# A change to a kernel

A Trainium2 kernel in raw Bass. Each change is traced through the code before it is run; then its result is given, and at the end why.

## The inputs

From the reference program:

~~~python
D_MODEL = 1024
BATCH = 1
SEQ = 256
DEPTH = 2
HEAD_DIM = 64
ATT_HEADS = D_MODEL // 128
ATT_WIDTH = ATT_HEADS * HEAD_DIM
DILATED_CONFIGS = ((128, 1), (512, 4), (2048, 16))
BLOCK = 128
ROPE_THETA = 10000.0
RWKV_HEAD = 64
RWKV_HEADS = D_MODEL // 128
RWKV_WIDTH = RWKV_HEADS * RWKV_HEAD
DECAY_LORA = 64
AAA_LORA = 64
GATE_LORA = 128
RWKV_COLS = 3 * RWKV_WIDTH + DECAY_LORA + AAA_LORA + GATE_LORA
GMLP_CHUNK = 128
GMLP_GROUPS = 8
GMLP_WIDTH = D_MODEL // 2
GMLP_GROUP_DIM = GMLP_WIDTH // GMLP_GROUPS
N_BRANCH = 3
IN_COLS = 3 * ATT_WIDTH + RWKV_COLS + 2 * GMLP_WIDTH + N_BRANCH * D_MODEL
D_FF = 2816
CONV_WIDTH = 3
RMS_EPS = 1e-6
LN_EPS = 1e-5
GN_EPS = 64e-5
NSA_HEADS = 8
NSA_GROUPS = 2
NSA_HPG = NSA_HEADS // NSA_GROUPS
NSA_DH = 64
CMP_BLOCK = 32
CMP_STRIDE = 16
CMP_HIDDEN = 256
SEL_BLOCK = 64
SEL_TOPN = 16
WINDOW = 512
Q_BLOCK = 64
GLA_HEADS = 4
GLA_DK = 128
GLA_DV = 256
GLA_RANK = 16
GLA_TAU = 16.0
GLA_CHUNK = 64
REL_BUCKETS = 32
EPS = 1e-6
def setup_inputs(seed=0):
    out = dict(first_inputs(seed))
    for name, value in second_inputs(seed + 1).items():
        if name != "x":
            out[name + "_2"] = value
    return out
def setup_inputs(seed=0):
    import zlib
    import numpy as np
    out = dict(_drawn_inputs(seed))
    spreads = {}
    factors = {'rwkv_w_up': 5.965,
     'rwkv_a0': 7.378,
     'rwkv_k_k': 4.948,
     'rwkv_k_a': 3.848,
     'rwkv_gn_w': 6.13,
     'rwkv_gn_b': 8.0,
     'gmlp_ln_g': 8.0,
     'gmlp_ln_b': 44.264,
     'gmlp_b_s': 4.614,
     'ffn_conv_b': 6.586,
     'cmp_pos_k_2': 4.334,
     'gla_a_b_2': 2.988}
    for name, (base, spread) in spreads.items():
        noise = np.random.default_rng([zlib.crc32(name.encode()), seed]).standard_normal(out[name].shape)
        drawn = base * np.exp(spread * noise) if base else spread * noise
        out[name] = __import__('jax').numpy.asarray(drawn.astype(out[name].dtype))
    for name, factor in factors.items():
        out[name] = (out[name] * factor).astype(out[name].dtype)
    return out
~~~

## The kernel

This version passes the check below. Parts that the changes do not touch are left out, as marked.

~~~python
from contextlib import ExitStack, contextmanager
import numpy as np
import concourse.bass as bass
from concourse import mybir
ALU = mybir.AluOpType
ACT = mybir.ActivationFunctionType
AX = mybir.AxisListType
F32 = mybir.dt.float32
F32R = mybir.dt.float32r
P = 128
TOK = 256
NT = TOK // P
# ... lines 13 to 17 left out
WIDTH = HEADS * DH
NB = WIDTH // P
D_FF = 2816
NF = D_FF // P
RWKV_COLS = 3 * WIDTH + 64 + 64 + 128
NZ = RWKV_COLS // P
# ... lines 24 to 38 left out
GH, GV = 4, 256
NG = GH * GV // P
CONSTS = ["ident", "blockones", "ones", "strict_up", "incl_up", "strict_lo"] + [f"level{i}" for i in range(6)] + ["lower0", "upper"]
def shape_constants():
# ... lines 43 to 45 left out
    m = {"ident": r == c, "blockones": (r // DH) == (c // DH), "ones": np.ones((P, P), bool),
# ... lines 47 to 72 left out
        self.sem, self.base = sem, 0
    def at(self, n):
        return self.base + n
class Steps(Signal):
# ... lines 77 to 79 left out
    def did(self, ins):
        ins.then_inc(self.sem, 1)
        self.base += 1
        return ins
    def settle(self, eng):
        eng.wait_ge(self.sem, self.moving + self.base)
# ... lines 86 to 91 left out
    steps.moving = it * per
    yield
    assert steps.base - start == per, (steps.base - start, per)
    steps.moving = 0
def repeat(eng, n, unroll, step, peel=0, steps=None, per=0):
# ... lines 97 to 100 left out
    if turns >= 2:
        with eng.Fori(0, turns) as it:
# ... lines 103 to 110 left out
class Program:
# ... lines 112 to 123 left out
    def flag(self, name):
        if name not in self.flags:
            self.flags[name] = Signal(self.sem(name))
        return self.flags[name]
    def all_flags(self):
        return [self.pe_steps, self.act_steps, self.dve_steps, self.pool_steps] + self.slot_landed + list(self.flags.values())
# ... lines 130 to 137 left out
def phase_end(block, k):
    k.phase += 1
    arrived = k.flag("phase_arrived")
    def meet(eng):
        eng.drain().then_inc(arrived.sem, 1)
        eng.wait_ge(arrived.sem, 4 * k.phase)
    @block.tensor
    def _(pe):
        meet(pe)
    @block.scalar
    def _(act):
        meet(act)
    @block.vector
    def _(dve):
        meet(dve)
    @block.gpsimd
    def _(pool):
        meet(pool)
# ... lines 156 to 174 left out
def split_low(eng, k, n, parity):
# ... lines 176 to 178 left out
    eng.wait_ge(k.flag("split_high").sem, n + 1)
    eng.tensor_tensor(k.low[slot][:], k.slots[slot][:], k.high[slot][:].bitcast(F32),
                      ALU.subtract).then_inc(k.flag("split_low").sem, 1)
# ... lines 182 to 190 left out
def bank_wait(eng, k, i, evac):
    for name in ("act_evac", "dve_evac"):
        s = k.flag(name)
        if name in evac:
            v = s.base + i - 1
            if not isinstance(i, int) or v > 0:
                eng.wait_ge(s.sem, v)
        elif isinstance(i, int) and i == 0 and s.base > 0:
            eng.wait_ge(s.sem, s.base)
def product(block, k, kind, width, groups, ktiles=KD, moving=None, stationary=None,
# ... lines 201 to 229 left out
    def program(eng, fn, s, split, st, per_steps):
        def read_out(i, j):
            eng.wait_ge(used.sem, i * per + (first + per))
            fn(i, j, k.pair[(group0 + j) % 2]).then_inc(s.sem, 1)
        def step(i, j):
            for h in range(per):
                if split:
                    split(eng, k, i * per + (first + h + 1), first + j * per + h + 1)
                if fn and h == 0 and j >= 1:
                    read_out(i - 1, j - 1)
        repeat(eng, groups, unroll, step, peel=max(peel, 1), steps=st, per=per_steps)
# ... lines 241 to 244 left out
    def _(eng):
        program(eng, act, k.flag("act_evac"), split_high, None, 0)
    @block.vector
    def _(eng):
        if dve or low == "vector":
            program(eng, dve, k.flag("dve_evac"), split_low if low == "vector" else None, k.dve_steps, dve_per)
    @block.gpsimd
    def _(eng):
        if low == "gpsimd":
            program(eng, None, None, split_low, None, 0)
# ... lines 255 to 258 left out
def ffn_order(pairs, downs):
    out = list(pairs[0])
    for i in range(1, len(pairs)):
        out += list(pairs[i]) + [downs[i - 1]]
    return out + [downs[-1]]
def ffn(block, k, add, conv=None):
# ... lines 265 to 326 left out
    def _(dve):
        def step(i, j):
# ... lines 329 to 332 left out
            if conv:
# ... lines 334 to 339 left out
                for s in (1, 2):
                    k.dve_steps.settle(dve)
# ... lines 342 to 352 left out
            k.dve_steps.settle(dve)
# ... lines 354 to 356 left out
            k.dve_steps.settle(dve)
            v.tensor_tensor(k.hid_low[:, j % 2, :], y, k.hid_high[:, j % 2, :].bitcast(F32), ALU.subtract
# ... lines 359 to 369 left out
def turn(block, k, src, ntiles, dst=None):
# ... lines 371 to 376 left out
    bank = lambda n: k.bank[4 + n][:, :].rearrange("p (b t) -> p b t", b=4)
    @block.tensor
    def _(pe):
        for n, (t, b) in enumerate(batches):
            for i in range(4):
                c = (4 * b + i) * P
                ins = nc.tensor.transpose(k.bank[4 + n][:, i * P:(i + 1) * P], src[:, t, c:c + P], k.c("ident"))
            ins.then_inc(turned.sem, 1)
    @block.scalar
    def _(act):
        for n, (t, b) in enumerate(batches):
            if dst is None:
                act.wait_ge(turned.sem, turned.at(n + 1))
                nc.scalar.copy(part(k.h_high, t, b), bank(n)).then_inc(high.sem, 1)
            elif n % 2 == 0:
                act.wait_ge(turned.sem, turned.at(n + 1))
                nc.scalar.copy(part(dst, t, b), bank(n))
    @block.vector
    def _(dve):
        for n, (t, b) in enumerate(batches):
            if dst is None:
                dve.wait_ge(high.sem, high.at(n + 1))
                nc.vector.tensor_tensor(part(k.h_low, t, b), bank(n), part(k.h_high, t, b).bitcast(F32), ALU.subtract)
            elif n % 2 == 1:
                dve.wait_ge(turned.sem, turned.at(n + 1))
                nc.vector.tensor_copy(part(dst, t, b), bank(n))
    turned.base += len(batches)
    if dst is None:
        high.base += len(batches)
def operand(block, k, src, half, free):
# ... lines 407 to 409 left out
    def _(act):
        act.wait_ge(used.sem, free)
        k.nc.scalar.copy(part(k.h_high), src).then_inc(high.sem, 1)
    @block.vector
    def _(dve):
        dve.wait_ge(high.sem, high.at(1))
        k.nc.vector.tensor_tensor(part(k.h_low), src, part(k.h_high).bitcast(F32), ALU.subtract).then_inc(low.sem, 1)
    @block.tensor
    def _(pe):
        pe.wait_ge(low.sem, low.at(1))
    high.base += 1
    low.base += 1
def rms_norm(block, k, gain, shift=None, eps=RMS_EPS, after=None):
# ... lines 423 to 425 left out
    def _(act):
# ... lines 427 to 430 left out
        nc.scalar.activation(k.stat[:, 4:6], k.stat[:, 2:4], ACT.Sqrt).then_inc(rooted.sem, 1)
# ... lines 432 to 434 left out
    def _(dve):
# ... lines 436 to 438 left out
        k.dve_steps.did(nc.vector.reciprocal(k.stat[:, 6:8], k.stat[:, 4:6]))
        k.dve_steps.settle(dve)
# ... lines 441 to 443 left out
        if shift is not None:
            k.dve_steps.settle(dve)
            for t in range(NT):
                k.dve_steps.did(nc.vector.tensor_tensor(k.xn[:, t, :], k.xn[:, t, :], shift, ALU.add))
# ... lines 448 to 452 left out
        self.tile, self.size, self.at = tile, size, 0
# ... lines 454 to 463 left out
def attention(block, k, qkv, yT):
# ... lines 465 to 472 left out
    S = a.take(HEADS, NT, TOK)
# ... lines 474 to 479 left out
    def rotate(op, steps, eng, t):
        src = qkv[:, t, 0:2 * WIDTH].rearrange("p (h x d) -> p x h d", h=16, x=2)
        dst = rot[:, t, :].rearrange("p (h x d) -> p x h d", h=16, x=2)
        cos = k.cos[:, t, :].unsqueeze(1).to_broadcast([P, 16, 32])
        sin = k.sin[:, t, :].unsqueeze(1).to_broadcast([P, 16, 32])
        for x, second in ((0, ALU.subtract), (1, ALU.add)):
            steps.did(op(part[:, t, 0], src[:, x], cos, ALU.mult))
            steps.did(op(part[:, t, 1], src[:, 1 - x], sin, ALU.mult))
            steps.settle(eng)
            steps.did(op(dst[:, x], part[:, t, 0], part[:, t, 1], second))
            steps.settle(eng)
    @block.vector
    def _(dve):
        rotate(nc.vector.tensor_tensor, k.dve_steps, dve, 0)
    @block.gpsimd
    def _(pool):
        rotate(nc.gpsimd.tensor_tensor, k.pool_steps, pool, 1)
# ... lines 497 to 508 left out
    def out(act, b):
        act.wait_ge(mixed.sem, mixed.at(2 * b + 2))
        nc.scalar.copy(yT[:, b, :], k.bank[4 + b % 2][:, 0:TOK]).then_inc(yread.sem, 1)
    @block.tensor
    def _(pe):
# ... lines 514 to 519 left out
        for h in range(HEADS):
# ... lines 521 to 523 left out
            for i, (t, s) in enumerate(((0, 0), (1, 0), (1, 1))):
                ins = nc.tensor.transpose(k.bank[6 + h % 2][:, i * P:(i + 1) * P], S[:, h, t, s * P:(s + 1) * P],
                                          k.c("ident"))
# ... lines 527 to 531 left out
    def _(dve):
# ... lines 533 to 551 left out
        k.dve_steps.settle(dve)
        nc.vector.reciprocal(rec[:, 0:16], tot[:, 0:16]).then_inc(rec_ready.sem, 1)
# ... lines 554 to 564 left out
    def _(act):
# ... lines 566 to 572 left out
                n = (t + 1) * P
                ins = nc.scalar.activation(S[:, h, t, 0:n], S[:, h, t, 0:n], ACT.Copy,
                                           scale=rec[:, 2 * h + t:2 * h + t + 1])
            ins.then_inc(scaled[0].sem, 1)
        for h in range(0, HEADS, 2):
            act.wait_ge(pturned.sem, pturned.at(h + 1))
            nc.scalar.copy(PT[:, h, :], k.bank[6 + h % 2][:, 0:384]).then_inc(pread[0].sem, 1)
            if h >= 2:
                out(act, h // 2 - 1)
        out(act, NB - 1)
    for s, n in ((scored, 16), (took, 16), (maxed, 16), (powered, 16), (rec_ready, 1), (scaled[0], 4), (scaled[1], 4),
                 (pturned, 8), (pread[0], 4), (pread[1], 4), (mixed, 8), (yread, 4)):
# ... lines 585 to 607 stand in the diff
    LEVELS = range(1, 6)
    wide8 = lambda x: x.rearrange("p (h t) -> p h t", h=HEADS)
    L, AK, RB, RK, Z, X, T = (k.arena.tile[:, k.gram_at + n * D:k.gram_at + (n + 1) * D] for n in range(7))
    AV = k.xn[:, 0, 0:WIDTH]
    over = lambda m, n=HEADS: k.c(m).unsqueeze(1).to_broadcast([P, n, P])
    head = lambda h: slice(64 * (h % 2), 64 * (h % 2) + 64)
    hp = lambda h: slice(((h % 2) * NB + h // 2) * P, ((h % 2) * NB + h // 2 + 1) * P)
    hv = lambda h: slice(h * DH, (h + 1) * DH)
    side = lambda x: slice(x * 512, (x + 1) * 512)
    heads = lambda x: range(x, HEADS, 2)
    grams, masked = k.flag("grams_done"), k.flag("grams_masked")
    lz, t_ready, second, z_added = (k.flag(n) for n in ("lz_done", "t_ready", "z_products", "z_added"))
# ... lines 620 to 627 left out
    def _(pe):
        for t in range(NT):
            tt = slice(t * P, (t + 1) * P)
            A_ = lambda h: AR[head(h), h // 2, 0, tt]
            R_ = lambda h: AR[head(h), h // 2, 1, tt]
            B_ = lambda h: BT[head(h), h // 2, tt]
            K_ = lambda h: KT[head(h), h // 2, tt]
# ... lines 635 to 648 left out
            for n, level in enumerate(LEVELS):
# ... lines 650 to 665 left out
                if level == 5:
                    for h in range(HEADS):
                        ins = nc_matmul(k, k.bank[7][:, hv(h)], AK[:, hp(h)], Vtok[:, t, hv(h)], True, True)
                    ins.then_inc(av.sem, 1)
            pe.wait_ge(z_added.sem, z_added.at(t * 10 + 10))
            for c in chunks(t):
# ... lines 672 to 674 left out
                for h in range(HEADS):
                    ins = nc_matmul(k, k.bank[h % 2][rows, (h // 2) * DH:(h // 2 + 1) * DH],
                                    AR[head(h), h // 2, 0, tokens(c)], now[head(h), h // 2, :], True, True)
                ins.then_inc(as_done.sem, 1)
                for h in range(HEADS):
                    ins = nc_matmul(k, k.bank[5][head(h), (h // 2) * 64:(h // 2) * 64 + 64], Ktok[rows, t, hv(h)],
                                    Vtok[rows, t, hv(h)], True, True)
# ... lines 682 to 689 left out
                for h in range(HEADS):
                    ins = nc_matmul(k, k.bank[6][head(h), (h // 2) * 64:(h // 2) * 64 + 64], now[head(h), h // 2, :],
                                    AR[head(h), h // 2, 1, tokens(c)], True, True)
                ins.then_inc(rs_done.sem, 1)
                pe.wait_ge(u_ready.sem, u_ready.at(c + 1))
                for h in range(HEADS):
                    ins = nc_matmul(k, k.bank[4][head(h), (h // 2) * 64:(h // 2) * 64 + 64], Btok[rows, t, hv(h)],
                                    U[rows, hv(h)], True, True)
                ins.then_inc(bu_done.sem, 1)
            for h in range(HEADS):
                o = k.bank[7][head(h), (h // 2) * P:(h // 2 + 1) * P]
                nc_matmul(k, o, U[:, hv(h)], RB[:, hp(h)], True, False)
                ins = nc_matmul(k, o, Vtok[:, t, hv(h)], RK[:, hp(h)], False, True)
            ins.then_inc(inner_done.sem, 1)
    @block.vector
    def _(dve):
        for t in range(NT):
# ... lines 707 to 711 left out
            steps.settle(dve)
            v.tensor_tensor(wide8(Z), wide8(Z), over("ident"), ALU.add)
            v.tensor_tensor(wide8(X), wide8(X), over("ident"), ALU.add).then_inc(masked.sem, 1)
            for n, dst, m in ((3, AK, "strict_up"), (4, RB, "incl_up")):
                dve.wait_ge(grams.sem, grams.at(5 * t + n))
                v.tensor_tensor(wide8(dst), wide8(big[n - 1]), over(m), ALU.mult)
# ... lines 718 to 732 left out
            for c in chunks(t):
# ... lines 734 to 743 left out
                steps.settle(dve)
# ... lines 745 to 748 left out
                steps.settle(dve)
# ... lines 750 to 753 left out
            yt = flat4(y)[:, :, t * P:(t + 1) * P]
            dve.wait_ge(rs_read.sem, rs_read.at(2 * t + 2))
            dve.wait_ge(inner_done.sem, inner_done.at(t + 1))
            v.tensor_tensor(yt, yt, flat4(k.bank[7]), ALU.add).then_inc(inner_read.sem, 1)
    @block.scalar
    def _(act):
        for t in range(NT):
            act.wait_ge(av.sem, av.at(t + 1))
            nc.scalar.copy(AV, k.bank[7]).then_inc(av_read.sem, 1)
            for c in chunks(t):
                act.wait_ge(rs_done.sem, rs_done.at(c + 1))
                nc.scalar.copy(flat4(y)[:, :, tokens(c)], k.bank[6][:, 0:256].rearrange("p (b t) -> p b t", b=NB)
# ... lines 766 to 769 left out
        s.base += NT * n
def rwkv(block, k, zT, wide, scratch, keep, yT):
    nc, v = k.nc, k.nc.vector
    steps = k.dve_steps
    AR, BT, KT, g, bonus, Btok, Ktok, Vtok, y, S, W, U, ends = keep
    T2, T3, T4, small = scratch
    T0, T1, T5 = (flat4(x) for x in (k.xn[:, 0, :], k.xn[:, 1, :], y))
    T2, T3, T4 = flat4(T2), flat4(T3), flat4(T4)
    T0f = k.xn[:, 0, :]
    diff = k.arena.tile[:, k.tok_at:k.tok_at + NZ * TOK].rearrange("p (b t) -> p b t", t=TOK)
    R, K, V = zT[:, 0:4, :], zT[:, 4:8, :], zT[:, 8:12, :]
    th, sgx = small[:, 0:TOK], small[:, TOK:2 * TOK]
    lora, g_up = wide[:, 0:WIDTH], wide[:, WIDTH:2 * WIDTH]
# ... lines 783 to 809 stand in the diff
            nc_matmul(k, o, k.c("ones")[0:1, :], k.w0[0:1, :], False, True)
# ... lines 811 to 816 stand in the diff
        nc.scalar.activation(T0f, big[0], ACT.Sigmoid)
        for b in range(NB):
            nc.scalar.activation(T1[:, b, :], four(1)[:, b, :], ACT.Sigmoid, bias=blk("a0", b))
    @block.vector
    def _(dve):
        v.tensor_copy(g, big[2])
        for b in range(NB):
            steps.did(v.tensor_scalar(T5[:, b, :], K[:, b, :], blk("k_k", b), None, ALU.mult))
    phase_end(block, k)
    @block.tensor
    def _(pe):
        for n, m in ((0, "incl_up"), (1, "strict_up")):
            for b in range(NB):
                for t in range(NT):
                    nc_matmul(k, four(n)[:, b, t * P:(t + 1) * P], T0f[:, t * WIDTH + b * P:t * WIDTH + (b + 1) * P],
                              k.c(m), True, True)
    @block.vector
    def _(dve):
        v.tensor_tensor(diff[:, 0:4, :], T5, T5, ALU.mult)
        for b in range(NB):
            steps.did(v.tensor_scalar(diff[:, 4 + b, :], T1[:, b, :], -1.0, blk("k_a", b), ALU.add, ALU.mult))
        steps.settle(dve)
        v.scalar_tensor_tensor(K, diff[:, 4:8, :], 1.0, K, ALU.add, ALU.mult)
    phase_end(block, k)
    @block.tensor
    def _(pe):
        for half in range(2):
            nc_matmul(k, big[2][:, half * 512:(half + 1) * 512], k.c("blockones"),
                      diff[:, 2 * half:2 * half + 2, :].rearrange("p b t -> p (b t)"), True, True)
    @block.scalar
    def _(act):
        nc.scalar.activation(T2, four(0), ACT.Exp, scale=-DECAY)
        nc.scalar.activation(T3, four(0), ACT.Exp, scale=DECAY)
        nc.scalar.activation(T4, four(1), ACT.Exp, scale=-DECAY)
    @block.vector
    def _(dve):
        steps.did(v.tensor_tensor(T0, R, K, ALU.mult))
        steps.settle(dve)
        for b in range(NB):
            v.tensor_scalar(T0[:, b, :], T0[:, b, :], blk("r_k", b), None, ALU.mult)
    phase_end(block, k)
    @block.tensor
    def _(pe):
        for half in range(2):
            nc_matmul(k, big[3][:, half * 512:(half + 1) * 512], k.c("blockones"), T0f[:, half * 512:(half + 1) * 512],
# ... lines 862 to 893 stand in the diff
    def head_sum(x):
        @block.tensor
        def _(pe):
            for half in range(2):
                nc_matmul(k, big[0][:, half * 512:(half + 1) * 512], k.c("blockones"), x[:, half * 512:(half + 1) * 512],
                          True, True)
        phase_end(block, k)
    head_sum(y)
    @block.vector
    def _(dve):
        steps.did(v.scalar_tensor_tensor(y, big[0], -1.0 / DH, y, ALU.mult, ALU.add))
        steps.settle(dve)
        v.tensor_tensor(T0f, y, y, ALU.mult)
# ... lines 907 to 909 left out
    def _(dve):
        v.tensor_scalar(T0f, big[0], 1.0 / DH, GN_EPS, ALU.mult, ALU.add)
    phase_end(block, k)
    @block.scalar
    def _(act):
        nc.scalar.activation(T0f, T0f, ACT.Sqrt)
    phase_end(block, k)
    @block.vector
    def _(dve):
        steps.did(v.reciprocal(T0f, T0f))
        steps.settle(dve)
        steps.did(v.tensor_tensor(y, y, T0f, ALU.mult))
        steps.settle(dve)
        for b in range(NB):
            steps.did(v.tensor_scalar(flat4(y)[:, b, :], flat4(y)[:, b, :], blk("gn_w", b), blk("gn_b", b), ALU.mult, ALU.add))
        steps.settle(dve)
        steps.did(v.tensor_tensor(y, y, bonus, ALU.add))
        steps.settle(dve)
        v.tensor_tensor(yT, flat4(y), flat4(g), ALU.mult)
    phase_end(block, k)
def flat4(x):
    return x.rearrange("p (b t) -> p b t", b=NB)
def gmlp(block, k, uv, w_s, yT):
    nc, v = k.nc, k.nc.vector
    steps = k.dve_steps
# ... lines 935 to 937 left out
    def _(pool):
        nc.gpsimd.tensor_tensor(w_s.rearrange("p (g i) -> p g i", g=HEADS), w_s.rearrange("p (g i) -> p g i", g=HEADS),
                                k.c("upper").unsqueeze(1).to_broadcast([P, HEADS, P]), ALU.mult)
    @block.vector
    def _(dve):
        for t in range(NT):
            steps.did(v.tensor_reduce(k.stat[:, t:t + 1], vv(t), AX.X, ALU.add))
        steps.settle(dve)
        steps.did(v.tensor_scalar(k.stat[:, 2:4], k.stat[:, 0:2], -1.0 / WIDTH, None, ALU.mult))
        steps.settle(dve)
# ... lines 948 to 951 left out
    def _(act):
        for t in range(NT):
            nc.scalar.activation(k.xn[:, t, 0:WIDTH], vv(t), ACT.Square, accum_out=k.stat[:, t:t + 1])
    phase_end(block, k)
    @block.vector
    def _(dve):
        v.tensor_scalar(k.stat[:, 2:4], k.stat[:, 0:2], 1.0 / WIDTH, LN_EPS, ALU.mult, ALU.add)
    phase_end(block, k)
    @block.scalar
    def _(act):
        nc.scalar.activation(k.stat[:, 4:6], k.stat[:, 2:4], ACT.Sqrt)
    phase_end(block, k)
    @block.vector
    def _(dve):
        steps.did(v.reciprocal(k.stat[:, 6:8], k.stat[:, 4:6]))
        steps.settle(dve)
        for t in range(NT):
            steps.did(v.scalar_tensor_tensor(vv(t), vv(t), k.stat[:, 6 + t:7 + t], ln_g, ALU.mult, ALU.mult))
        steps.settle(dve)
# ... lines 971 to 974 left out
    def _(pe):
        for t in range(NT):
            for g in range(HEADS):
                nc_matmul(k, k.bank[4 + t][:, g * 64:(g + 1) * 64], w_s[:, g * P:(g + 1) * P],
                          uv[:, t, WIDTH + g * 64:WIDTH + (g + 1) * 64], True, True)
    phase_end(block, k)
    @block.vector
    def _(dve):
        for t in range(NT):
            for g in range(HEADS):
                u = uv[:, t, g * 64:(g + 1) * 64]
                v.scalar_tensor_tensor(u, k.bank[4 + t][:, g * 64:(g + 1) * 64], k.col["b_s"][:, g:g + 1], u, ALU.add,
# ... lines 987 to 990 left out
def chunk_arrays():
# ... lines 992 to 998 left out
    def ffn(a, g, d):
        return ffn_order(list(zip(channel(a), channel(g))), [tiles(d[r:r + 2 * P]) for r in range(0, D_FF, 2 * P)])
# ... lines 1001 to 1008 left out
FIRST_COLS = {"c": KD, "mu": NZ, "a0": NB, "k_k": NB, "k_a": NB, "r_k": NB, "gn_w": NB, "gn_b": NB,
              "conv_w": 3 * NF, "conv_b": NF, "b_s": HEADS}
FIRST_WIDE = {"lora": WIDTH, "g_up": WIDTH, "w_s": HEADS * P}
def first_small(v, l):
    col = lambda a: a.reshape(-1, P).T
    cols = [col(v["c"][0]), col(v["rwkv_mu"][l]), col(v["rwkv_a0"][l]), col(v["rwkv_k_k"][l]), col(v["rwkv_k_a"][l]),
            col(v["rwkv_r_k"][l].reshape(-1)), col(v["rwkv_gn_w"][l]), col(v["rwkv_gn_b"][l]),
            col(v["ffn_conv_w"][l].reshape(-1)), col(v["ffn_conv_b"][l]), v["gmlp_b_s"][l].T]
# ... lines 1017 to 1022 left out
    out, at = {}, 0
# ... lines 1024 to 1027 left out
def modulation(block, k, weights, cact, rowb, ring, sums):
# ... lines 1029 to 1034 left out
    def _(sp):
        for n in range(groups * KD):
            if n >= ADA_SLOTS:
                sp.wait_ge(used.sem, n + 1 - ADA_SLOTS)
            sp.dma_start(ring[n % ADA_SLOTS], weights[n]).then_inc(landed[n % ADA_SLOTS].sem, 16)
    @block.vector
    def _(dve):
        dve.wait_ge(c_ready.sem, c_ready.at(1))
        for n in range(groups * KD):
# ... lines 1044 to 1046 left out
            if kt == 0:
# ... lines 1048 to 1053 left out
                k.dve_steps.settle(dve)
# ... lines 1055 to 1070 left out
    def copy_out(act, g):
        act.wait_ge(summed.sem, first_sum + g + 1)
        for half in range(2):
            at = g * SLOT + half * D
            ins = nc.scalar.copy(mod_flat(k)[:, at:at + D], both(g)[half])
        ins.then_inc(copied.sem, 1)
    @block.scalar
    def _(act):
        for g in range(groups - 1):
            copy_out(act, g)
    @block.vector
    def _(dve):
        dve.wait_ge(copied.sem, copied.at(1))
# ... lines 1084 to 1090 left out
def first_layer(block, k, A, l):
    nc = k.nc
    a = k.arena
    a.at = 0
# ... lines 1095 to 1105 left out
    def _(act):
        act.dma_start(k.cols1[:], row("cols1").rearrange("a p n -> (a p) n")).then_inc(k.flag("cols_landed").sem, 16)
        for dst, src in ((rowb[0:1, :], row("rows1")[:, 0:6 * D]), (k.w0[0:1, :], row("rows1")[:, 6 * D:6 * D + WIDTH]),
                         (spread, row("spread1")[:, 0:2 * D].partition_broadcast(P).rearrange("p a n -> p (a n)"))):
            act.dma_start(dst, src).then_inc(small.sem, 16)
        act.wait_ge(k.flag("cols_landed").sem, 16)
        nc.scalar.activation(cact, k.col["c"], ACT.Silu).then_inc(k.flag("c_ready").sem, 1)
# ... lines 1113 to 1116 left out
    def scale_gain(scale, n):
        @block.vector
        def _(dve):
            k.dve_steps.did(nc.vector.scalar_tensor_tensor(mod[:, scale, :], mod[:, scale, :], 1.0,
                                                           spread[:, n * D:(n + 1) * D], ALU.add, ALU.mult))
            k.dve_steps.settle(dve)
# ... lines 1123 to 1126 left out
    def _(act):
        split_high(act, k, 0, 0)
    @block.vector
    def _(dve):
        split_low(dve, k, 0, 0)
    turn(block, k, k.xn, KD)
    phase_end(block, k)
    a.at = body
    att = a.take(NT, 3 * WIDTH)
    product(block, k, "token", 512, 3, stationary=tok,
            act=lambda i, j, ps: nc.scalar.copy(att[:, 0, i * 512:(i + 1) * 512], ps[:, 0, :]),
# ... lines 1138 to 1141 left out
    a.at = body
    AR = mod[:, 0:2, :].rearrange("p m n -> p (m n)").rearrange("p (b x t) -> p b x t", b=NB, x=2)
    BT, KT = a.take(NB, TOK), a.take(NB, TOK)
    g, bonus = (yT[:, n * NB:(n + 1) * NB, :].rearrange("p b t -> p (b t)") for n in (2, 1))
    k.tok_at = a.at
    Btok, Ktok, Vtok = (a.take(NT, WIDTH) for _ in range(3))
# ... lines 1148 to 1150 left out
    zT = a.take(NZ, TOK)
# ... lines 1152 to 1155 left out
    def _(act):
        act.dma_start(lora, row("wide1")[:, :, 0:2 * WIDTH].rearrange("a p n -> (a p) n")).then_inc(small.sem, 16)
    small.base += 16
    zcopy = lambda f: lambda i, j, ps: f(zT[:, 2 * i:2 * i + 2, :].rearrange("p b t -> p (b t)"), ps[:, 0, :])
    product(block, k, "channel", 256, NZ // 2, moving=k.h_parts, unroll=8, act=zcopy(nc.scalar.copy))
    @block.tensor
    def _(pe):
        pe.wait_ge(small.sem, small.base)
    phase_end(block, k)
    rwkv(block, k, zT, lora, scratch, (AR, BT, KT, g, bonus, Btok, Ktok, Vtok, y, S, W, U, ends), yT[:, NB:2 * NB, :])
    a.at = body
# ... lines 1167 to 1169 left out
    def _(act):
        act.dma_start(k.ln, row("spread1")[:, 2 * D:2 * D + 2 * WIDTH].partition_broadcast(P).rearrange("p a n -> p (a n)")
                      ).then_inc(small.sem, 16)
        act.dma_start(w_s, row("wide1")[:, :, 2 * WIDTH:].rearrange("a p n -> (a p) n")).then_inc(small.sem, 16)
        act.wait_ge(small.sem, small.base + 32)
# ... lines 1175 to 1180 left out
    a.at = body
    gates = a.take(NT, 3 * D)
    product(block, k, "token", 512, 6, stationary=tok, act=both(lambda o, i: nc.scalar.activation(o, i, ACT.Sigmoid), gates))
# ... lines 1184 to 1194 left out
    def merge(op, steps, eng, t):
        for n in (1, 2):
            steps.did(op(gates[:, t, 0:D], gates[:, t, 0:D], gates[:, t, n * D:(n + 1) * D], ALU.add))
            steps.settle(eng)
    @block.vector
    def _(dve):
        merge(nc.vector.tensor_tensor, k.dve_steps, dve, 0)
    @block.gpsimd
    def _(pool):
        merge(nc.gpsimd.tensor_tensor, k.pool_steps, pool, 1)
# ... lines 1205 to 1212 left out
    a.at = body
    k.ffn_act, k.ffn_conv = a.take(2, 512), a.take(2, 512)
    ffn(block, k, lambda dve, half, ps: gated_add(k, half, ps, mod[:, 5, :]),
        conv=(k.col["conv_w"].rearrange("p (j b) -> p j b", j=3), k.col["conv_b"]))
    phase_end(block, k)
def gated_add(k, i, ps, gate):
# ... lines 1219 to 1221 left out
    k.dve_steps.settle(k.nc.vector)
    for t in range(NT):
        ins = k.nc.vector.tensor_tensor(k.x[:, t, cols], k.x[:, t, cols], k.xn[:, t, cols], ALU.add)
# ... lines 1225 to 1249 left out
    a.at = 0
# ... lines 1251 to 1253 left out
    def _(dve):
        dve.wait_ge(loaded.sem, 32)
        for h in range(HEADS):
            v.tensor_scalar(cols[0:32, h, :], k.c("ones")[0:32, :], table[0:32, h:h + 1], None, ALU.mult)
        v.memset(line[:, :, TOK:512], NEG)
    phase_end(block, k)
    @block.tensor
    def _(pe):
        for h in range(HEADS):
            nc_matmul(k, k.bank[h][:, 0:TOK], cols[0:32, h, :], onehot[0:32, :], True, True)
    phase_end(block, k)
    @block.vector
    def _(dve):
        for h in range(HEADS):
            v.tensor_copy(line[:, h, 0:TOK], k.bank[h][:, 0:TOK])
# ... lines 1269 to 1278 left out
    k.arena.at = 0
# ... lines 1280 to 1288 left out
def compress(block, k, pairs, keysT, values):
# ... lines 1290 to 1310 left out
    def _(act):
        nc.scalar.copy(parts[0], whole)
    phase_end(block, k)
    @block.vector
    def _(dve):
        v.tensor_tensor(parts[1], whole, parts[0].bitcast(F32), ALU.subtract)
# ... lines 1317 to 1329 left out
    def _(act):
        for c in range(first + 1, first + 5):
            split_high(act, k, c, c)
    @block.vector
    def _(dve):
        for c in range(first + 1, first + 5):
            split_low(dve, k, c, c)
# ... lines 1337 to 1339 left out
    def _(act):
        for n in range(2):
            nc.scalar.activation(hid_tok[0:2 * NC, n, :], k.bank[4 + n][0:2 * NC, 0:2 * P], ACT.Silu)
    phase_end(block, k)
    @block.tensor
    def _(pe):
        for n in range(2):
            for hb in range(2):
                at = (2 * n + hb) * 2 * NC
                nc.tensor.transpose(k.bank[7][:, at:at + 2 * NC], hid_tok[0:2 * NC, n, hb * P:(hb + 1) * P],
                                    k.c("ident")[0:2 * NC, 0:2 * NC])
    phase_end(block, k)
    @block.vector
    def _(dve):
        v.tensor_copy(hid.rearrange("p n b c -> p (n b c)"), k.bank[7][:, 0:8 * NC])
# ... lines 1355 to 1365 left out
    def _(dve):
        for half in range(2):
            v.tensor_copy(keysT[half * 64:half * 64 + 64, 0:2 * NC], k.bank[4][0:64, 0:2 * NC])
        v.tensor_copy(values[0:NC, :], k.bank[5][0:NC, 0:2 * DH])
    phase_end(block, k)
    a.at = mark
def nsa(block, k, qT, keysT, valuesT, kc, vc, gates, oT):
# ... lines 1373 to 1375 left out
    S = a.take(HEADS, NT, 2 * TOK)
# ... lines 1377 to 1424 left out
    def _(dve):
        k.dve_steps.did(v.reciprocal(k.rec[:, 0:48], k.tot[:, 0:48]))
        k.dve_steps.settle(dve)
        v.tensor_tensor(k.rec[:, 0:48], k.rec[:, 0:48], gates, ALU.mult)
# ... lines 1429 to 1432 left out
    base = lambda h: 4 * (h % 2)
# ... lines 1434 to 1446 left out
    def _(pe):
        for h in range(HEADS):
# ... lines 1449 to 1453 left out
            for n in range(2):
                for i, (t, s) in enumerate(((0, 0), (1, 0), (1, 1))):
                    nc.tensor.transpose(k.bank[base(h) + n][:, i * P:(i + 1) * P],
                                        S[:, h, t, n * TOK + s * P:n * TOK + (s + 1) * P], k.c("ident"))
            for t in range(NT):
                ins = nc.tensor.transpose(k.bank[base(h) + 2][0:NC, t * P:(t + 1) * P], C[:, h, t, 0:NC], k.c("ident"))
# ... lines 1460 to 1463 left out
    def out(act, b):
        act.wait_ge(mixed.sem, mixed.at(2 * b + 2))
        nc.scalar.copy(oT[:, b, :], k.bank[3 + 4 * (b % 2)][:, 0:TOK]).then_inc(yread.sem, 1)
    @block.scalar
    def _(act):
# ... lines 1469 to 1473 left out
        for h in range(HEADS):
# ... lines 1475 to 1479 left out
            nc.scalar.copy(PT[:, h % 2, 0, :], k.bank[base(h)][:, 0:384]).then_inc(pread[0].sem, 1)
# ... lines 1481 to 1503 left out
    a.at = mark
def gla(block, k, qT, kT, vb, rb, alT, gain, oT):
    nc, v = k.nc, k.nc.vector
    steps = k.dve_steps
# ... lines 1508 to 1512 left out
    qd, ks = a.take(GH, TOK), a.take(GH, TOK)
    kst, AT = a.take(NT, WIDTH), a.take(NT * GH, P)
# ... lines 1515 to 1518 left out
    def _(pe):
        for t in range(NT):
            d = big[0][:, t * WIDTH:(t + 1) * WIDTH]
            nc_matmul(k, d, alT[0:16, t * P:(t + 1) * P], k.a_w2[0:16, :], True, False)
            nc_matmul(k, d, k.c("ones")[0:1, :], k.w0[0:1, :], False, True)
    phase_end(block, k)
    @block.scalar
    def _(act):
        k.act_steps.did(nc.scalar.activation(ex, big[0], ACT.Abs))
        k.act_steps.settle(act)
        k.act_steps.did(nc.scalar.activation(ex, ex, ACT.Exp, scale=-1.0))
        k.act_steps.settle(act)
        nc.scalar.activation(ex, ex, ACT.Ln, bias=1.0)
    phase_end(block, k)
    @block.vector
    def _(dve):
        v.scalar_tensor_tensor(la, big[0], 0.0, ex, ALU.min, ALU.subtract)
    phase_end(block, k)
    @block.tensor
    def _(pe):
        for h in range(GH):
            for t in range(NT):
                nc_matmul(k, flat4(big[0])[:, h, t * P:(t + 1) * P], la[:, t * WIDTH + h * P:t * WIDTH + (h + 1) * P],
                          k.c("incl_up"), True, True)
    phase_end(block, k)
    @block.vector
    def _(dve):
        v.tensor_copy(B, flat4(big[0]))
    phase_end(block, k)
    @block.vector
    def _(dve):
        last = chunks(B)[:, :, :, CHUNK - 1:CHUNK]
        for h in range(GH):
            v.tensor_tensor(chunks(ks)[:, h], last[:, h].to_broadcast([P, NCH, CHUNK]), chunks(B)[:, h], ALU.subtract)
    @block.scalar
    def _(act):
        nc.scalar.activation(qd, flat4(big[0]), ACT.Exp, scale=1.0 / 16)
        nc.scalar.activation(ki, flat4(big[0]), ACT.Exp, scale=-1.0 / 16)
        nc.scalar.activation(ends, B[:, :, CHUNK - 1:TOK:CHUNK], ACT.Exp, scale=1.0 / 16)
    phase_end(block, k)
    @block.scalar
    def _(act):
        nc.scalar.activation(ks, ks, ACT.Exp, scale=1.0 / 16)
    @block.vector
    def _(dve):
        v.tensor_tensor(qd, qd, qT, ALU.mult)
        v.tensor_tensor(ki, ki, kT, ALU.mult)
    phase_end(block, k)
    @block.vector
    def _(dve):
        v.tensor_tensor(ks, ks, kT, ALU.mult)
        v.memset(S[:, 0], 0.0)
    @block.tensor
    def _(pe):
        for n in range(NT * GH):
            h, t = n % GH, slice((n // GH) * P, (n // GH + 1) * P)
            nc_matmul(k, big[1][:, n * P:(n + 1) * P], ki[:, h, t], qd[:, h, t], True, True)
    phase_end(block, k)
    @block.vector
# ... lines 1578 to 1584 stand in the diff
        now, nxt = S[:, c % 2], S[:, (c + 1) % 2]
        @block.tensor
        def _(pe):
            for h in range(GH):
                vv = vb[:, t, h * GV:(h + 1) * GV]
                d = big[0][rows, h * GV:(h + 1) * GV]
                nc_matmul(k, d, qd[:, h, cc], now[:, h, :], True, False)
                nc_matmul(k, d, AT[:, t * GH + h, p0:p0 + 64], vv, False, True)
                nc_matmul(k, big[1][:, h * GV:(h + 1) * GV], kst[rows, t, h * P:(h + 1) * P], vv[rows], True, True)
        phase_end(block, k)
        @block.vector
        def _(dve):
            for h in range(GH):
                v.scalar_tensor_tensor(nxt[:, h, :], now[:, h, :], ends[:, h, c:c + 1],
                                       big[1][:, h * GV:(h + 1) * GV], ALU.mult, ALU.add)
        @block.scalar
        def _(act):
            nc.scalar.copy(o[rows, t, :], big[0][rows, :])
# ... lines 1603 to 1605 left out
    def _(act):
        for t in range(NT):
            for h in range(GH):
                nc.scalar.activation(k.xn[:, t, h * GV:(h + 1) * GV], o[:, t, h * GV:(h + 1) * GV], ACT.Square,
                                     accum_out=ss[:, t * GH + h:t * GH + h + 1])
    phase_end(block, k)
    @block.vector
    def _(dve):
        v.tensor_scalar(k.tot[:, 0:8], ss, 1.0 / GV, RMS_EPS, ALU.mult, ALU.add)
    phase_end(block, k)
    @block.scalar
    def _(act):
        nc.scalar.activation(k.rec[:, 0:8], k.tot[:, 0:8], ACT.Sqrt)
    phase_end(block, k)
    @block.vector
    def _(dve):
        steps.did(v.reciprocal(ss, k.rec[:, 0:8]))
        steps.settle(dve)
# ... lines 1624 to 1628 left out
        steps.settle(dve)
# ... lines 1630 to 1634 left out
    a.at = mark
def second_layer(block, k, A, l):
    nc = k.nc
    a = k.arena
    a.at = HEADS * NT * TOK
# ... lines 1640 to 1650 left out
    def _(act):
        spread = row("spread2").partition_broadcast(P).rearrange("p a n -> p (a n)")
        act.dma_start(k.spread[:], spread[:, 0:D]).then_inc(gain_landed.sem, 16)
        for dst, src in ((cols, row("cols2").rearrange("a p n -> (a p) n")),
                         (k.a_w2[0:16, :], row("a_w2").rearrange("a p n -> (a p) n")), (k.w0[0:1, :], row("rows2")),
                         (out_norm, spread[:, 3 * D:4 * D])):
            act.dma_start(dst, src).then_inc(small.sem, 16)
# ... lines 1658 to 1660 left out
        def _(dve):
            dve.wait_ge(gain_landed.sem, 16 * (n + 1))
# ... lines 1663 to 1665 left out
            def _(act):
                act.dma_start(k.spread[:], row("spread2")[:, (n + 1) * D:(n + 2) * D].partition_broadcast(P).rearrange(
                    "p a n -> p (a n)")).then_inc(gain_landed.sem, 16)
    def feed_forward(n):
        a.at = body
# ... lines 1671 to 1673 left out
            def _(act):
                split_high(act, k, 0, 0)
            @block.vector
            def _(dve):
                split_low(dve, k, 0, 0)
# ... lines 1679 to 1684 left out
    a.at = body
# ... lines 1686 to 1692 left out
    def _(act):
        act.wait_ge(small.sem, small.at(0))
        nc.scalar.copy(small_high, w_small)
    norm(1)
    @block.vector
    def _(dve):
        nc.vector.tensor_tensor(small_low, w_small, small_high.bitcast(F32), ALU.subtract)
# ... lines 1700 to 1708 left out
    def split_pairs(i, j, ps):
        for n in range(2):
            for g in range(2):
                for par in range(2):
                    ins = nc.scalar.copy(pairs[par * 64:par * 64 + 64, n, g, :],
# ... lines 1714 to 1716 left out
    def both_halves(dst):
        def out(i, j, ps):
            for g in range(2):
                for half in range(2):
                    ins = nc.scalar.copy(dst[half * 64:half * 64 + 64, g, :], ps[g * 64:g * 64 + 64, 0, 0:TOK])
# ... lines 1722 to 1727 left out
    def _(pe):
        for kt in range(KD):
            ins = split_product(k, k.bank[4][0:SMALL, 0:TOK], (small_high[:, kt, :], small_low[:, kt, :]), k.h_parts(kt),
                                kt == 0, kt == KD - 1)
    phase_end(block, k)
    @block.tensor
    def _(pe):
        for n in range(2):
            for t in range(NT):
                nc.tensor.transpose(k.bank[5][:, (2 * n + t) * P:(2 * n + t + 1) * P], valuesT[:, n, t * P:(t + 1) * P],
                                    k.c("ident"))
    @block.scalar
    def _(act):
        nc.scalar.activation(gatesT[GATE_AT:SMALL, :], k.bank[4][GATE_AT:SMALL, 0:TOK], ACT.Sigmoid)
        nc.scalar.copy(alT[0:16, :], k.bank[4][0:16, 0:TOK])
    phase_end(block, k)
    @block.tensor
    def _(pe):
        for t in range(NT):
            nc_matmul(k, k.bank[6][:, t * 24:(t + 1) * 24], gatesT[GATE_AT:SMALL, t * P:(t + 1) * P],
                      k.c("ident")[GATE_AT:SMALL, GATE_AT:SMALL], True, True)
    @block.scalar
    def _(act):
        nc.scalar.copy(values.rearrange("p n t d -> p (n t d)"), k.bank[5])
    phase_end(block, k)
    @block.scalar
    def _(act):
        nc.scalar.copy(gates, k.bank[6][:, 0:48])
    compress(block, k, pairs, kc, vc)
    nsa(block, k, qT, [keys[:, 0], keys[:, 1]], [values[:, 0], values[:, 1]], kc, vc, gates, oT)
    a.at = mixers
    qb, kb, vb, rb = a.take(GH, TOK), a.take(GH, TOK), a.take(NT, GH * GV), a.take(NT, GH * GV)
    for dst, scale in ((qb, P ** -0.5), (kb, 1.0)):
        product(block, k, "channel", 256, 2, moving=k.h_parts, unroll=4,
                act=lambda i, j, ps, dst=dst, scale=scale: nc.scalar.activation(
                    flat(dst[:, 2 * i:2 * i + 2, :]), ps[:, 0, :], ACT.Copy, scale=scale))
    token_out = lambda op, dst: (lambda i, j, ps: [op(dst[:, t, i * 512:(i + 1) * 512], ps[:, t, :]) for t in range(NT)][-1])
# ... lines 1765 to 1769 left out
    a.at = mixers
    gm = a.take(NT, 2 * D)
    product(block, k, "token", 512, 4, stationary=tok,
            act=token_out_dyn(lambda o, i: nc.scalar.activation(o, i, ACT.Sigmoid), gm))
# ... lines 1774 to 1783 left out
    def _(dve):
        nc.vector.tensor_tensor(gm[:, 0, 0:D], gm[:, 0, 0:D], gm[:, 0, D:2 * D], ALU.add)
    @block.gpsimd
    def _(pool):
        nc.gpsimd.tensor_tensor(gm[:, 1, 0:D], gm[:, 1, 0:D], gm[:, 1, D:2 * D], ALU.add)
# ... lines 1789 to 1795 left out
def token_out_dyn(op, dst):
    def out(i, j, ps):
        for t in range(NT):
            ins = op(dst[:, t, bass.ds(i * 512, 512)], ps[:, t, :])
# ... lines 1800 to 1804 left out
        ins = k.nc.vector.scalar_tensor_tensor(k.x[:, t, cols], ps[:, t, :], factor, k.x[:, t, cols], ALU.mult, ALU.add)
    return ins
def build(nc, A, O, dump=None):
    with ExitStack() as ctx:
# ... lines 1809 to 1823 left out
        k.col = columns(k.cols1, FIRST_COLS)
# ... lines 1825 to 1830 left out
        k.bank = [banks[i // 2][:, i % 2, :] for i in range(8)]
# ... lines 1832 to 1836 left out
            def _(sp):
                sp.dma_start(square[:], A["c_square"]).then_inc(loaded, 16)
                sp.dma_start(rows[:], A["c_rows"]).then_inc(loaded, 16)
                sp.dma_start(k.x[:], A["x"].rearrange("a (t p) n -> p (a t) n", p=P)).then_inc(loaded, 16)
            @block.vector
            def _(dve):
                dve.wait_ge(loaded, 48)
# ... lines 1844 to 1852 left out
            def _(sp):
                sp.dma_start(k.spread[:, 0:D], A[name].partition_broadcast(P).rearrange("p a n -> p (a n)")
                             ).then_inc(small.sem, 16)
            @block.vector
            def _(dve):
                dve.wait_ge(small.sem, 16)
# ... lines 1859 to 1864 left out
            def _(dve):
                nc.vector.tensor_copy(k.x[:], k.xn[:])
# ... lines 1867 to 1876 left out
            def _(sp):
                sp.wait_ge(k.flag("phase_arrived").sem, 4 * k.phase)
                sp.dma_start(O["out"].rearrange("a (t p) n -> p (a t) n", p=P), k.xn[:]).then_inc(stored, 16)
                sp.wait_ge(stored, 16)
# ... lines 1881 to 1907 left out
~~~

## The check

Each version is built for the chip and then run in the instruction-level simulator with its race detector on. The run must end, and the outputs must be finite and agree with the reference within bounds. A version can fail by a data race, a semaphore race, a deadlock, NaN or inf, wrong values, a read of memory that it has not written, or a refusal by the build. The simulator fills memory that was never written with NaN and refuses most reads of bytes that still belong to an earlier tile.

## Change 1, to the kernel above

~~~diff
--- before.py
+++ after.py
@@ -585,23 +585,22 @@
         s.base += n
     phase_end(block, k)
     a.at = mark
-def turn_back(block, k, src, dst):
+def turn_back(block, k, src, dst, bank):
     turned, read = k.flag("turned"), k.flag("turn_read0")
     nc = k.nc
     @block.tensor
     def _(pe):
         for t in range(NT):
             for b in range(NB):
-                ins = nc.tensor.transpose(k.bank[4 + t][:, b * P:(b + 1) * P], src[:, b, t * P:(t + 1) * P], k.c("ident"))
+                ins = nc.tensor.transpose(k.bank[bank + t][:, b * P:(b + 1) * P], src[:, b, t * P:(t + 1) * P], k.c("ident"))
             ins.then_inc(turned.sem, 1)
     @block.scalar
     def _(act):
         for t in range(NT):
             act.wait_ge(turned.sem, turned.at(t + 1))
-            nc.scalar.copy(dst[:, t, :], k.bank[4 + t][:, :]).then_inc(read.sem, 1)
+            nc.scalar.copy(dst[:, t, :], k.bank[bank + t][:, :]).then_inc(read.sem, 1)
     turned.base += NT
     read.base += NT
-    phase_end(block, k)
 def delta_rule(block, k, AR, BT, KT, Btok, Ktok, Vtok, S, W, U, ends, y):
     nc, v, big = k.nc, k.nc.vector, k.big
     steps = k.dve_steps
@@ -783,27 +782,37 @@
     big = k.big
     four = lambda i: flat4(big[i])
     blk = lambda name, b: k.col[name][:, b:b + 1]
+    diffed, shifted, lora_in = k.flag("token_diffs"), k.flag("shifted"), k.flag("lora_inputs")
+    def differences(eng, lo, hi):
+        eng.tensor_tensor(diff[:, lo:hi, 1:TOK], zT[:, lo:hi, 0:TOK - 1], zT[:, lo:hi, 1:TOK], ALU.subtract)
+        return eng.tensor_scalar(diff[:, lo:hi, 0:1], zT[:, lo:hi, 0:1], -1.0, None, ALU.mult)
+    def shift(b):
+        return v.scalar_tensor_tensor(zT[:, b, :], diff[:, b, :], k.col["mu"][:, b:b + 1], zT[:, b, :], ALU.mult, ALU.add)
     @block.gpsimd
     def _(pool):
-        nc.gpsimd.tensor_tensor(diff[:, 0:7, 1:TOK], zT[:, 0:7, 0:TOK - 1], zT[:, 0:7, 1:TOK], ALU.subtract)
-        nc.gpsimd.tensor_scalar(diff[:, 0:7, 0:1], zT[:, 0:7, 0:1], -1.0, None, ALU.mult)
-    @block.vector
-    def _(dve):
-        v.tensor_tensor(diff[:, 7:NZ, 1:TOK], zT[:, 7:NZ, 0:TOK - 1], zT[:, 7:NZ, 1:TOK], ALU.subtract)
-        v.tensor_scalar(diff[:, 7:NZ, 0:1], zT[:, 7:NZ, 0:1], -1.0, None, ALU.mult)
-    phase_end(block, k)
-    @block.vector
-    def _(dve):
-        for b in list(range(12, NZ)) + list(range(12)):
-            v.scalar_tensor_tensor(zT[:, b, :], diff[:, b, :], k.col["mu"][:, b:b + 1], zT[:, b, :], ALU.mult, ALU.add)
-    phase_end(block, k)
-    @block.scalar
-    def _(act):
+        differences(nc.gpsimd, 0, 5).then_inc(diffed.sem, 1)
+    @block.vector
+    def _(dve):
+        steps.did(differences(v, 12, NZ))
+        steps.settle(dve)
+        for b in range(12, NZ):
+            ins = shift(b)
+        ins.then_inc(shifted.sem, 1)
+        steps.did(differences(v, 5, 12))
+        steps.settle(dve)
+        for b in range(5, 12):
+            shift(b)
+        dve.wait_ge(diffed.sem, diffed.at(1))
+        for b in range(5):
+            shift(b)
+    @block.scalar
+    def _(act):
+        act.wait_ge(shifted.sem, shifted.at(1))
         nc.scalar.activation(th[0:64, :], zT[0:64, 12, :], ACT.Tanh)
-        nc.scalar.activation(sgx, zT[:, 13, :], ACT.Sigmoid)
-    phase_end(block, k)
-    @block.tensor
-    def _(pe):
+        nc.scalar.activation(sgx, zT[:, 13, :], ACT.Sigmoid).then_inc(lora_in.sem, 1)
+    @block.tensor
+    def _(pe):
+        pe.wait_ge(lora_in.sem, lora_in.at(1))
         for t in range(NT):
             o = big[0][:, t * WIDTH:(t + 1) * WIDTH]
             nc_matmul(k, o, th[0:64, t * P:(t + 1) * P], lora[0:64, :], True, False)
@@ -811,6 +820,8 @@
         for b in range(NB):
             nc_matmul(k, big[1][:, b * TOK:(b + 1) * TOK], lora[64:P, b * P:(b + 1) * P], zT[64:P, 12, :], True, True)
             nc_matmul(k, big[2][:, b * TOK:(b + 1) * TOK], g_up[:, b * P:(b + 1) * P], sgx, True, True)
+    for s in (diffed, shifted, lora_in):
+        s.base += 1
     phase_end(block, k)
     @block.scalar
     def _(act):
@@ -862,32 +873,35 @@
                       True, True)
     @block.scalar
     def _(act):
-        nc.scalar.activation(diff[:, 4:8, :], four(2), ACT.Sqrt)
+        nc.scalar.activation(diff[:, 0:4, :], four(2), ACT.Sqrt)
     @block.gpsimd
     def _(pool):
         nc.gpsimd.tensor_copy(ends, T2[:, :, CHUNK - 1:TOK:CHUNK])
         nc.gpsimd.tensor_tensor(AR[:, :, 1, :], R, T2, ALU.mult)
         nc.gpsimd.tensor_tensor(KT, K, T3, ALU.mult)
     phase_end(block, k)
-    @block.vector
-    def _(dve):
-        v.tensor_tensor(flat4(bonus), four(3), V, ALU.mult)
-        steps.did(v.tensor_scalar(diff[:, 4:8, :], diff[:, 4:8, :], 1e-12, None, ALU.max))
+    b_ready = k.flag("b_ready")
+    turn_back(block, k, V, Vtok, 4)
+    turn_back(block, k, KT, Ktok, 0)
+    @block.vector
+    def _(dve):
+        steps.did(v.tensor_scalar(diff[:, 0:4, :], diff[:, 0:4, :], 1e-12, None, ALU.max))
         steps.settle(dve)
-        steps.did(v.reciprocal(diff[:, 4:8, :], diff[:, 4:8, :]))
+        steps.did(v.reciprocal(diff[:, 0:4, :], diff[:, 0:4, :]))
         steps.settle(dve)
-        steps.did(v.tensor_tensor(T5, T5, diff[:, 4:8, :], ALU.mult))
+        steps.did(v.tensor_tensor(T5, T5, diff[:, 0:4, :], ALU.mult))
         steps.settle(dve)
-        v.scalar_tensor_tensor(AR[:, :, 0, :], T5, -1.0, T4, ALU.mult, ALU.mult)
         steps.did(v.tensor_tensor(T1, T5, T1, ALU.mult))
         steps.settle(dve)
-        v.tensor_tensor(BT, T1, T3, ALU.mult)
-    phase_end(block, k)
-    for src, dst in ((BT, Btok), (KT, Ktok), (V, Vtok)):
-        turn_back(block, k, src, dst)
-    @block.vector
-    def _(dve):
+        v.tensor_tensor(BT, T1, T3, ALU.mult).then_inc(b_ready.sem, 1)
+        v.scalar_tensor_tensor(AR[:, :, 0, :], T5, -1.0, T4, ALU.mult, ALU.mult)
+        v.tensor_tensor(flat4(bonus), four(3), V, ALU.mult)
         v.memset(S[:, 0], 0.0)
+    @block.tensor
+    def _(pe):
+        pe.wait_ge(b_ready.sem, b_ready.at(1))
+    turn_back(block, k, BT, Btok, 2)
+    b_ready.base += 1
     phase_end(block, k)
     delta_rule(block, k, AR, BT, KT, Btok, Ktok, Vtok, S, W, U, ends, y)
     phase_end(block, k)
@@ -1578,7 +1592,8 @@
     def _(dve):
         v.tensor_tensor(AT, big[1].rearrange("p (n t) -> p n t", t=P),
                         k.c("incl_up").unsqueeze(1).to_broadcast([P, NT * GH, P]), ALU.mult)
-    turn_back(block, k, ks, kst)
+    turn_back(block, k, ks, kst, 4)
+    phase_end(block, k)
     for c in range(NCH):
         t, p0 = c // 2, 64 * (c % 2)
         rows, cc = slice(p0, p0 + 64), slice(c * CHUNK, (c + 1) * CHUNK)
~~~

### Trace

1. Hunks in order.
   - `turn_back` takes `bank`, writes `k.bank[bank + t]` for t=0,1, and loses its closing `phase_end`. Semaphores `turned` and `turn_read0`.
   - The head of `rwkv` merges three phases (differences; shift; Tanh/Sigmoid plus lora matmuls) into one, under `token_diffs`, `shifted`, `lora_inputs`. Buffers `diff`, `zT`, `th`, `sgx`, PSUM `big[0..2]`.
   - Sqrt goes to `diff[:, 0:4, :]` instead of `4:8`. The three turn_backs use banks 4, 0 and 2 and run beside the vector chain, with `b_ready` before the last. The memset of `S` moves into the same phase.
   - `gla` passes bank 4 and adds its own `phase_end`.

2. When do bases advance relative to the waits? `turn_back` calls `turned.at(t + 1)` inside a decorated function and then does `turned.base += NT`. `phase_end` bumps `k.phase` and uses it inside functions too, across many calls. Both only work if bodies run at decoration, so each `at` sees the base before its own bump.

3. Block independence in the differences. `diff[:, lo:hi, 1:TOK]` reads `zT[:, lo:hi, 0:TOK - 1]` and `1:TOK`, always in the same block b. `shift(b)` reads diff[b], rewrites zT[b]. Hence shifting blocks 12 and 13 cannot disturb `differences(v, 5, 12)` or Pool's 0..4. The ranges 0..4, 5..11, 12..13 cover NZ = (1536+256)/128 = 14 once each.

4. Vector chain, first trip: tensor_tensor on 12:14, then tensor_scalar on column 0 with `steps.did`, then `settle`. Only the second instruction increments. Is the first one finished at that count? The Trainium skill's PSUM page describes the VectorE, ScalarE and GpSimdE queues as strict FIFO. The kernel also leans on this in delta_rule: the Z add carries no increment and the X add after it carries `masked`. The engine-attached increment of the later instruction therefore covers the earlier one. Shifts 12 and 13 follow; the increment sits on b=13, and b=12 precedes it. The second trip for 5..11 has its own did and settle, with base one higher.

5. Pool against Vector on blocks 0..4. Pool runs tensor_tensor, then tensor_scalar with `diffed`. Vector does `dve.wait_ge(diffed.sem, diffed.at(1))` before shift(0), which reads Pool's diff and overwrites zT that Pool reads. Could one Q7 core still be on the first instruction when the second completes? The skill's GPSIMD page says each core starts N+1 after its own share of N, and completion needs all eight cores with reads and writes done. So `diffed` at 1 means both instructions are through on every core. Pool's second instruction reads zT and writes column 0; the first writes columns 1..255. No Pool-to-Pool dependency exists.

6. Scalar and Tensor in that phase. `act.wait_ge(shifted.sem, shifted.at(1))` precedes Tanh on zT 12 and Sigmoid on zT 13. `lora_in` is on the Sigmoid, with Tanh ahead in the same queue. Tensor waits for it before using `th`, `sgx` and `zT[64:P, 12, :]`; the last is ordered through Vector→Scalar→Tensor. Targets are big[0], big[1], big[2]; nobody else in the phase touches PSUM. Both `lora` and the previous product end before the `phase_end` ahead of `rwkv`. K, R and V (blocks 0..11) are first consumed after the next `phase_end`, which drains Vector. The allocation of `small` is left out, so whether `th` and `sgx` alias anything live is not shown.

7. Does moving Sqrt to `diff[:, 0:4, :]` destroy a live value? Blocks 0..3 hold T5 squared, whose reader is the blockones matmul into big[2]. That matmul stands one phase earlier, behind a `phase_end`. Blocks 4..7 fed `scalar_tensor_tensor(K, diff[:, 4:8, :], ...)`, also earlier. Both are dead by then.

8. The important alias: diff starts at `k.tok_at`, set just before `Btok, Ktok, Vtok` are taken, each NT*WIDTH = 1024 words. diff blocks are 256 words. So Btok = diff 0..3, Ktok = diff 4..7, Vtok = diff 8..11.
   - Scalar writes Vtok and Ktok while Vector works on diff 0..3: words 2048..3071 and 1024..2047 against 0..1023. Disjoint, and the move from 4:8 to 0:4 is what makes it so.
   - Btok does overlay the live diff. Last Vector read: T5 times `diff[:, 0:4, :]`, with did and settle, then T1 (settled), then BT with `b_ready`. Tensor waits for `b_ready`, transposes, increments `turned`; Scalar waits for `turned` and writes Btok. The chain orders the overwrite after the read.

9. Semaphore values, with `turned` base T. Tensor: V gives T+1, T+2; KT gives T+3, T+4; after the `b_ready` wait BT gives T+5, T+6. Scalar waits for exactly these in order. One engine increments, in program order, so no wait can be met by the wrong increment. Does anything circle? Vector waits only for its own steps, so `b_ready` always comes; Scalar never blocks Tensor, since no one waits on `turn_read0` here. No deadlock. All four new flags get their base bump.

10. Banks in the merged phase. Transposes go to 4,5, then 0,1, then 2,3: six distinct banks, so no reuse ahead of a Scalar copy. Vector reads `four(3)`, i.e. big[3]. The definition of `big` is left out; each entry is 1024 columns, two banks, and with `k.bank` from `banks[i // 2]` big[3] reads as banks 6 and 7. Vector then never meets Tensor or Scalar. Earlier readers: Sqrt of four(2) (banks 4,5) ended at the `phase_end`; Exp of four(0) and four(1) a phase before. Each bank's transposes are fp32 with nothing accumulating, so cleared bits hurt nothing.

11. Reordered vector operations. `T1 = T5*T1` follows settle on T5; BT follows settle on T1. AR[:, :, 0] reads T5 (settled) and T4, writes a half of AR other than Pool's earlier `AR[:, :, 1]`. Bonus reads V while Tensor reads V: two reads. T5 lives in y, untouched until delta_rule. KT was written by Pool before the `phase_end`, so transposing it at once is covered.

12. `v.memset(S[:, 0], 0.0)` now runs beside transposes of V, KT and BT. The line that takes S is left out. Printed order puts the token arrays, the missing lines, then zT, and `keep` lists S separately from zT, BT and KT. Nothing printed suggests an overlap, though the allocation itself is unseen. delta_rule starts after a `phase_end` that drains all four engines, so Btok, Ktok, Vtok, AR and S are complete.

13. `gla`: bank 4 reproduces the old `4 + t`, and the added `phase_end` restores the removed one. Vector's AT reads big[1], banks 2,3, beside transposes into 4,5.

14. Weighing: no fault found. The riskiest new access is Scalar's write of Btok over `diff[:, 0:4, :]`, closed by `pe.wait_ge(b_ready.sem, b_ready.at(1))` after the settled T5 product. Next is Vector's overwrite of zT 0..4, closed by `dve.wait_ge(diffed.sem, diffed.at(1))`. The remainder of doubt lies in the unseen allocations of `small` and S. The forecast is that the version passes.

Verdict before the run: it passes the check (chance of passing: 88 in 100).

### Result

The version passed the check.

## Why change 1 passed

A near version produced NaN or inf:

~~~text
NonfiniteError: pair1 has 7928 nonfinite elements, 12.09716796875%
~~~

From that version to this one:

~~~diff
--- before.py
+++ after.py
@@ -593,5 +593,5 @@
         for t in range(NT):
             for b in range(NB):
-                ins = nc.tensor.transpose(k.bank[4 + t][:, b * P:(b + 1) * P], src[:, b, t * P:(t + 1) * P], k.c("ident"))
+                ins = nc.tensor.transpose(k.bank[bank + t][:, b * P:(b + 1) * P], src[:, b, t * P:(t + 1) * P], k.c("ident"))
             ins.then_inc(turned.sem, 1)
     @block.scalar
@@ -599,8 +599,7 @@
         for t in range(NT):
             act.wait_ge(turned.sem, turned.at(t + 1))
-            nc.scalar.copy(dst[:, t, :], k.bank[4 + t][:, :]).then_inc(read.sem, 1)
+            nc.scalar.copy(dst[:, t, :], k.bank[bank + t][:, :]).then_inc(read.sem, 1)
     turned.base += NT
     read.base += NT
-    phase_end(block, k)
 def delta_rule(block, k, AR, BT, KT, Btok, Ktok, Vtok, S, W, U, ends, y):
     nc, v, big = k.nc, k.nc.vector, k.big
@@ -875,5 +874,5 @@
     @block.scalar
     def _(act):
-        nc.scalar.activation(diff[:, 4:8, :], four(2), ACT.Sqrt)
+        nc.scalar.activation(diff[:, 0:4, :], four(2), ACT.Sqrt)
     @block.gpsimd
     def _(pool):
@@ -887,9 +886,9 @@
     @block.vector
     def _(dve):
-        steps.did(v.tensor_scalar(diff[:, 4:8, :], diff[:, 4:8, :], 1e-12, None, ALU.max))
+        steps.did(v.tensor_scalar(diff[:, 0:4, :], diff[:, 0:4, :], 1e-12, None, ALU.max))
         steps.settle(dve)
-        steps.did(v.reciprocal(diff[:, 4:8, :], diff[:, 4:8, :]))
+        steps.did(v.reciprocal(diff[:, 0:4, :], diff[:, 0:4, :]))
         steps.settle(dve)
-        steps.did(v.tensor_tensor(T5, T5, diff[:, 4:8, :], ALU.mult))
+        steps.did(v.tensor_tensor(T5, T5, diff[:, 0:4, :], ALU.mult))
         steps.settle(dve)
         steps.did(v.tensor_tensor(T1, T5, T1, ALU.mult))
~~~

The easiest break is an alias. `diff` starts at `k.tok_at`, where `Btok, Ktok, Vtok` are taken, each 1024 words against 256 per `diff` block. Ktok is therefore diff blocks 4 to 7. The norm now sits in blocks 0 to 3, under Btok, through `nc.scalar.activation(diff[:, 0:4, :], four(2), ACT.Sqrt)`. Btok is written only after `pe.wait_ge(b_ready.sem, b_ready.at(1))` and the `turned` wait, both behind the chain's last read of those blocks.

The near version kept the norm in `diff[:, 4:8, :]` and a `phase_end` inside `turn_back`. The diff between the two leaves the calls in the same order, so KT's copy into Ktok ended before the Vector chain began. That is ordered, so it is no race: the chain read tokens of K as the norm. The line with `1e-12, None, ALU.max` turns every negative one into 1e-12, and `reciprocal` makes that 1e12. The values scale T5 and overwrite Ktok, so the delta rule most likely overflows; the message names only `pair1`, with 7928 nonfinite elements. The deciding rule comes from the code: two views of the same words.

The blocks 4 to 7 were safe in the kernel before change 1 because the chain finished before any `turn_back` ran.

The trace in hindsight. Step 8 decided it: Ktok is diff 4 to 7, and "the move from 4:8 to 0:4 is what makes it so". The near run bears that out. Step 1 is false in "merges three phases": the head of `rwkv` had four, with three `phase_end` calls removed between them. Steps 6, 10, 12 and 13 rested partly on left-out lines: the allocation of `small` and S and the definition of `big`. The pass settles those for the simulator. Step 4's reading that one increment covers the earlier Vector instruction is an inference from FIFO order; the pass supports it for the checker, and the chip is not run.

To carry over. When work is moved beside or after copies into buffers that overlay a scratch tile, convert both to word ranges and check that each scratch value's last read precedes the copy onto its words; a barrier placed after the copy orders the overwrite but does not save the value.
